# A change to a kernel

A Trainium2 kernel in raw Bass. Each change is traced through the code before it is run; then its result is given, and at the end why.

## The inputs

From the reference program:

~~~python
D_MODEL = 1024
BATCH = 1
SEQ = 512
DEPTH = 1
CHUNK = 64
Q_BLOCK = 128
MEM_LEN = 256
MIX_WIDTH = D_MODEL
FOX_WIDTH = MIX_WIDTH // 2
FOX_HEAD_DIM = 64
FOX_HEADS = FOX_WIDTH // FOX_HEAD_DIM
GLA_WIDTH = MIX_WIDTH - FOX_WIDTH
GLA_HEADS = 4
GLA_VALUE_DIM = GLA_WIDTH // GLA_HEADS
GLA_KEY_DIM = GLA_VALUE_DIM // 2
GLA_KEY_WIDTH = GLA_HEADS * GLA_KEY_DIM
GLA_GATE_RANK = 16
GLA_TAU = 16.0
XATTN_HEADS = 4
XATTN_HEAD_DIM = D_MODEL // XATTN_HEADS
D_FF = 4 * D_MODEL
EPS = 1e-6
IN_SIZES = (FOX_WIDTH, FOX_WIDTH, FOX_WIDTH, FOX_HEADS,
            GLA_KEY_WIDTH, GLA_KEY_WIDTH, GLA_WIDTH, GLA_GATE_RANK, GLA_WIDTH)
IN_WIDTH = sum(IN_SIZES)
HEAD_DIM = 64
DA_HEADS = 8
DA_V_DIM = 2 * HEAD_DIM
NSA_HEADS = 16
NSA_GROUPS = 2
NSA_HPG = NSA_HEADS // NSA_GROUPS
CMP_BLOCK = 32
CMP_STRIDE = 16
CMP_HIDDEN = 256
SLC_BLOCK = 64
SLC_TOPN = 16
WIN = 512
SLC_Q_BLOCK = 64
D_FF_2 = 2816
ROPE_THETA = 10000.0
NEG_INF = -1e30
FORCE_SCORE = 1e9
NSA_GATE_W = 3 * NSA_HEADS
def setup_inputs(seed=0):
    out = dict(first_inputs(seed))
    for name, value in second_inputs(seed + 1).items():
        if name != "x":
            out[name + "_2"] = value
    return out
def setup_inputs(seed=0):
    import zlib
    import numpy as np
    out = dict(_drawn_inputs(seed))
    spreads = {}
    factors = {'norm_mix_g': 2.891,
     'fox_b_f': 3.05,
     'fox_q_norm_g': 8.0,
     'fox_k_norm_g': 8.0,
     'gla_b_gate': 8.0,
     'gla_out_norm_g': 6.88,
     'norm_xattn_g': 8.0,
     'norm_mem_g': 8.0,
     'xattn_q_norm_g': 8.0,
     'xattn_k_norm_g': 8.0,
     'norm_mlp_g': 3.374,
     'ffn1_norm_2': 4.391,
     'mix_norm_2': 3.837,
     'da_head_norm_2': 35.056,
     'cmp_pos_2': 24.956,
     'ffn2_norm_2': 13.514}
    for name, (base, spread) in spreads.items():
        noise = np.random.default_rng([zlib.crc32(name.encode()), seed]).standard_normal(out[name].shape)
        drawn = base * np.exp(spread * noise) if base else spread * noise
        out[name] = __import__('jax').numpy.asarray(drawn.astype(out[name].dtype))
    for name, factor in factors.items():
        out[name] = (out[name] * factor).astype(out[name].dtype)
    return out
~~~

## The kernel

This version passes the check below. Parts that the changes do not touch are left out, as marked.

~~~python
from contextlib import ExitStack
import numpy as np
import concourse.bass as bass
from concourse import mybir
ALU = mybir.AluOpType
ACT = mybir.ActivationFunctionType
F32 = mybir.dt.float32
F32R = mybir.dt.float32r
AX = mybir.AxisListType
PART = 128
T, M, D = 512, 256, 1024
KT = D // PART
PC = 256
QT = T // PART
HALF = 64
D_FF, D_FF2 = 4096, 2816
CMP_L, CMP_S = 32, 16
NCMP = (T - CMP_L) // CMP_S + 1
# ... lines 19 to 23 left out
W1_COL, at = {}, 0
# ... lines 25 to 27 left out
W2_COL, at = {}, 0
# ... lines 29 to 31 left out
P0, at = {}, 0
# ... lines 33 to 40 left out
P = {name_: P0["mix2"] + n_ for n_, name_ in enumerate(SEQ)}
# ... lines 42 to 50 left out
ROWS, at = {}, 0
# ... lines 52 to 86 left out
    parts, where, at = [], {}, 0
# ... lines 88 to 119 left out
CONSTS, CAT = constants()
# ... lines 121 to 136 left out
def build(nc, d, out):
    ctx = ExitStack()
    with ctx:
        def sb(name, shape, dt=F32):
            return ctx.enter_context(nc.sbuf_tensor(name, shape, dt))
        def sem(name):
            return ctx.enter_context(nc.semaphore(name))
        h = sb("h", [PART, KT, T])
        xh = sb("xh", [PART, KT, T], F32R)
        xl = sb("xl", [PART, KT, T], F32R)
        ah = sb("ah", [PART, KT, T], F32R)
        al = sb("al", [PART, KT, T], F32R)
        raw = sb("raw", [PART, 2, KT, PC])
        wh = sb("wh", [PART, 2, KT, PC], F32R)
        wl = sb("wl", [PART, 2, KT, PC], F32R)
        cst = sb("cst", [PART, CONSTS.shape[1]])
# ... lines 153 to 163 left out
        N_rs = sb("N_rs", [PART, T])
# ... lines 165 to 170 left out
        arena = sb("arena", [PART, AW])
# ... lines 172 to 190 left out
        ps = [bank("score0"), bank("score1")]
        pt = [bank("turned0"), bank("turned1")]
        po = [bank("mix0"), bank("mix1")]
        def c_(name, n, rows=PART):
            return cst[0:rows, CAT[name]:CAT[name] + n]
        ident = c_("ident", PART)
# ... lines 197 to 200 left out
        ld_const, ld_early, ld_gain, ld_mem, ld_late = sem("ld_const"), sem("ld_early"), sem("ld_gain"), sem("ld_mem"), sem("ld_late")
        ld_x = [sem("ld_x" + str(n)) for n in range(5)]
        X_LOAD = [0, 1, 2, 2, 3, 3, 4, 4]
        ld_f, f_hi, f_lo = sem("ld_f"), sem("f_hi"), sem("f_lo")
        ld_h = [sem("ld_h" + str(n)) for n in range(2)]
        raw_in = [sem("raw_in0"), sem("raw_in1")]
        hi_done, conv_done = sem("hi_done"), sem("conv_done")
        hi_half, lo_half = [sem("hi_half0"), sem("hi_half1")], sem("lo_half")
        lin_done = sem("lin_done")
        lin_freed = [sem("lin_freed0"), sem("lin_freed1")]
        nm_sq, nm_ac, nm_mm, nm_std, nm_rs, nm_dg, nm_bc, nm_rb, nm_hi, nm_lo = (
            sem("nm_" + n) for n in ("sq", "ac", "mm", "std", "rs", "dg", "bc", "rb", "hi", "lo"))
        mm_sq, mm_ac, mm_mm, mm_std, mm_rs, mm_dg, mm_bc, mm_rb, mm_hi, mm_lo, mm_x = (
            sem("mm_" + n) for n in ("sq", "ac", "mm", "std", "rs", "dg", "bc", "rb", "hi", "lo", "x"))
        sm_done, sm_z = sem("sm_done"), sem("sm_z")
        hn_sq, hn_mm, hn_v, hn_std, hn_t, hn_c, hn_b, hn_out = (sem("hn_" + n) for n in ("sq", "mm", "v", "std", "t", "c", "b", "out"))
        hn_x, hn_hi, hn_lo = sem("hn_x"), sem("hn_hi"), sem("hn_lo")
        xn_sq, xn_mm, xn_std, xn_rs, xn_out = (sem("xn_" + n) for n in ("sq", "mm", "std", "rs", "out"))
        xq_r, xq_ms, xq_std, xq_v, xa_m = sem("xq_r"), sem("xq_ms"), sem("xq_std"), sem("xq_v"), sem("xa_m")
        ls_a, ls_v = sem("ls_a"), sem("ls_v")
        at_s, at_m, at_p = ([sem(f"at_{n}{a}") for a in range(2)] for n in "smp")
        at_n, at_t, at_pt, at_o, at_r, at_cf, at_sc = (sem("at_" + n) for n in ("n", "t", "pt", "o", "r", "cf", "sc"))
        cs_a, cs_m, cs_s = sem("cs_a"), sem("cs_m"), sem("cs_s")
        fin_n, fin_ss, fin_std, fin_rs = sem("fin_n"), sem("fin_ss"), sem("fin_std"), sem("fin_rs")
        gr_in = sem("gr_in")
        fin_t, fin_g, fin_hi, fin_read = sem("fin_t"), sem("fin_g"), sem("fin_hi"), sem("fin_read")
        rp_in = [sem("rp_in0"), sem("rp_in1")]
        rp_a, rp_c, rp_d, rp_s = sem("rp_a"), sem("rp_c"), sem("rp_d"), sem("rp_s")
        gl_g, gl_z, gl_y, gl_f, gl_a, gl_at, gl_i, gl_s, gl_oi, gl_on = (
# ... lines 230 to 235 stand in the diff
        vt_t, vt_c, ht_s, cs_r, gt_t, gt_c = sem("vt_t"), sem("vt_c"), sem("ht_s"), sem("cs_r"), sem("gt_t"), sem("gt_c")
        gt_s, gt_v = sem("gt_s"), sem("gt_v")
        zero_s = sem("zero_s")
        out_t, out_d = sem("out_t"), sem("out_d")
        e_half, e_add, e_sq, e_ac = sem("e_half"), sem("e_add"), sem("e_sq"), sem("e_ac")
        out_c = [sem("out_c" + str(t)) for t in range(QT)]
        lp_in = arena[:, 16000:16000 + 4 * HALF].rearrange("p (a n) -> p a n", a=4)
        A = Arena()
# ... lines 244 to 247 left out
        A = Arena()
        SM, PB, PTs = A(2, T), A(2, 2, T), A(2, T)
        att_end = A.at
        A = Arena(1024)
        A(T)
        X_h1, X_h2, X_std, X_inv, X_rs = (A(QT, 16) for _ in range(5))
        A = Arena(3072)
        H_sq = A(2, T)
        X_l = SM[0:16, 0, :]
        A = Arena(att_end)
# ... lines 258 to 267 left out
        A = Arena(16300)
        G_dec = A(2, T // HALF)
        A = Arena()
        G_kn, G_at, G_S, G_sq = A(2, 2 * PART), A(2, 2, 2 * HALF), A(2, PART), A(4, PART)
        A = Arena(2048)
# ... lines 273 to 277 left out
        A = Arena(att_end)
        A = Arena(att_end + 2 * T)
        M_sq, M_acc, M_dg = A(2, M), A(M), A(2, PART)
        N_rsm = M_sq[:, 0, :]
        A = Arena(att_end)
# ... lines 283 to 286 left out
        A = Arena(16316)
        C_r2, C_ms, C_inv, C_rq, C_nrq = A(QT), A(QT), A(QT), A(4 * QT), A(4 * QT)
        A = Arena(N_end)
        E_t, E_u = A(2, T), A(2, T)
        A = Arena(att_end)
        S_kd, S_v = A(2, 2, T), A(2, QT, PART)
        S_kc, S_vc = A(2, 2 * CKEY), A(2, 2, 2 * HALF)
        S_gate = A(QT, 48)
        mix2_at = A.at
        D_q, D_k, D_V = [], [], []
        for slot in range(2):
            if slot:
                D_on = A(2, QT, PART)
            D_q.append(A(2, T))
            D_k.append(A(2, T))
            D_V.append(A(QT, PC))
        D_t = A(2, T)
        assert A.at <= AW, A.at
# ... lines 305 to 311 stand in the diff
        A = Arena(mix2_at)
        S_qr, S_q0, S_sg = A(2, T), A(2, T), A(2, T)
# ... lines 314 to 321 stand in the diff
        w_out, w_out2 = tiles(d["w_out"]), tiles(d["w_out_2"][0])
        xwq, xwkv, xwo = tiles(d["xattn_wq"]), tiles(d["xattn_wkv"]), tiles(d["xattn_wo"])
        mw1, mw2 = tiles(d["mlp_w1"]), tiles(d["mlp_w2"])
        ffw = {n: tuple(tiles(d[f"{n}_{w}_2"][0]) for w in ("w1", "w3", "w2")) for n in ("ffn1", "ffn2")}
# ... lines 326 to 331 left out
        def _(sp):
            sp.dma_start(gT[:], d["gains"]).then_inc(ld_gain, 16)
            sp.dma_start(raw[:, 0, :, 0:SMALL], d["small"]).then_inc(raw_in[0], 16)
# ... lines 335 to 338 left out
            def first_panel(half, signal):
                ks = slice(half * KT // 2, (half + 1) * KT // 2)
                sp.dma_start(raw[:, P0["fqk"] % 2, ks, :], w_in[:, ks, W1_COL["fq"]:W1_COL["fq"] + PC]).then_inc(signal, 16)
# ... lines 342 to 345 left out
            def load(p, s, src):
                if not (isinstance(p, int) and p < 2):
                    sp.wait_ge(conv_done, p - 1)
                sp.dma_start(raw[:, s, 0:src.shape[1], 0:src.shape[2]], src).then_inc(raw_in[s], 16)
            def run(p0, n, w, col, rows=KT):
                if n <= 2:
                    for j in range(n):
                        load(p0 + j, (p0 + j) % 2, w[:, 0:rows, col + j * PC:col + (j + 1) * PC])
                    return
                for i in range(0, n // 2):
                    for j in range(2):
                        load(i * 2 + (p0 + j), (p0 + j) % 2, w[:, 0:rows, bass.ds(i * (2 * PC) + (col + j * PC), PC)])
            sp.dma_start(cst[:, 0:EARLY], d["consts"][:, 0:EARLY]).then_inc(ld_early, 16)
# ... lines 359 to 362 left out
            sp.dma_start(cst[:, EARLY:], d["consts"][:, EARLY:]).then_inc(ld_const, 16)
# ... lines 364 to 411 left out
            def swap(n, dst, raw):
                if n >= 2:
                    sp.wait_ge(rp_d, n - 1)
                for b in range(4):
                    sp.dma_start(dst[32 * b:32 * b + 32, :], raw[32 * (b ^ 1):32 * (b ^ 1) + 32, :]).then_inc(rp_in[n % 2], 16)
# ... lines 417 to 452 left out
        def _(pe):
            pe.sem_inc(fin_t, FINIT)
            def product(o, w, x, first, last):
                nc.tensor.matmul(o, w[0], x[0], start=first, stop=False)
                nc.tensor.matmul(o, w[0], x[1], start=False, stop=False)
                return nc.tensor.matmul(o, w[1], x[0], start=False, stop=last)
            def begin(p, c):
                pe.wait_ge(lin_freed[c], freed(p))
            def panel_t(p, s, act, n=T, kt=KT, each=None, at={}):
                pe.wait_ge(conv_done, p + 1)
                for c in range(2):
# ... lines 464 to 472 left out
                    mm.then_inc(lin_done, 1)
            def panel_n(p, s, act, tiles_=((0, 1), (2, 3)), at={}):
                pe.wait_ge(conv_done, p + 1)
                for c in range(2):
# ... lines 477 to 484 left out
                    mm.then_inc(lin_done, 1)
# ... lines 486 to 506 left out
            def spread_mem():
                pe.wait_ge(mm_dg, 1)
                nc.tensor.matmul(po[1][:, M:2 * M], ones, M_dg.rearrange("p a b -> p (a b)"), start=True, stop=True).then_inc(mm_bc, 1)
# ... lines 510 to 535 left out
            def run(steps):
                for _ in steps:
                    pass
# ... lines 539 to 806 left out
            def chunks_paired(p, act, pairs, each):
                pe.wait_ge(conv_done, p + 1)
                for c in range(2):
                    begin(p, c)
                for ks in pairs:
                    yield
                    for k in ks:
                        each(k)
                        for c in range(2):
                            cols = slice(c * PART, (c + 1) * PART)
                            mm = product(pl[c][:, :], (wh[:, p % 2, k, cols], wl[:, p % 2, k, cols]), (act[0][:, k, :], act[1][:, k, :]), k == 0, k == KT - 1)
                            if k == KT - 1:
                                mm.then_inc(lin_done, 1)
# ... lines 820 to 879 left out
            for u in range(2):
                tok = slice(u * 2 * PART, (u + 1) * 2 * PART)
                pe.wait_ge(fin_read, F0["xa"] + 6 + u + 1)
                for k in (6, 7):
                    for c in range(2):
                        p, cols = P0["xo"], slice(c * PART, (c + 1) * PART)
                        mm = product(pl[c][:, tok], (wh[:, p % 2, k, cols], wl[:, p % 2, k, cols]), (ah[:, k, tok], al[:, k, tok]), False, u == 1 and k == KT - 1)
                        if u and k == KT - 1:
                            mm.then_inc(lin_done, 1)
# ... lines 889 to 912 left out
            panel_t(p, p % 2, X, each=normed("mix2"), at={(1, 0): lambda: sums("mix2"), (1, 3): lambda: spread("mix2")})
            panel_t(P["kv1"], P["kv1"] % 2, X)
# ... lines 915 to 926 stand in the diff
                for br in range(2):
                    pe.wait_ge(lin_freed[1], freed(P[f"kv{br + 1}"]) + 1)
                    for t in range(QT):
                        mm = nc.tensor.transpose(pt[br][:, t * PART:(t + 1) * PART], S_vT[:, br, t * PART:(t + 1) * PART], ident)
                    mm.then_inc(vt_t, 1)
            def compress(a, part):
                q = P[f"cmp{2 * a + part}"]
# ... lines 934 to 945 stand in the diff
                pe.wait_ge(ht_s, 2)
                for a in range(2):
                    for c in range(2):
                        mm = nc.tensor.transpose(pt[1][:, (2 * a + c) * 2 * NCMP:(2 * a + c + 1) * 2 * NCMP], S_hT[0:2 * NCMP, a, c * PART:(c + 1) * PART],
                                                 cst[0:2 * NCMP, CAT["ident"]:CAT["ident"] + 2 * NCMP])
                mm.then_inc(vt_t, 1)
                yield
# ... lines 953 to 958 stand in the diff
                for g in range(2):
                    for c in range(2):
                        mm = nc.tensor.matmul(po[1][0:NCMP, g * HALF:(g + 1) * HALF], S_h1[:, 1, c, g * NCMP:(g + 1) * NCMP], S_w2v[:, c, :],
# ... lines 962 to 966 left out
            def da_panels(it, at={}, after_q=None, after_k=None):
                yield from chunks(P[f"q{it}"], X, at)
                if after_q:
                    after_q()
                yield from chunks(P[f"k{it}"], X)
                if after_k:
                    after_k()
                yield from chunks_n(P[f"v{it}"], X)
            def da(it):
                sl = it % 2
                def pair(pieces, first):
# ... lines 978 to 982 left out
                    def mix():
# ... lines 984 to 986 left out
                        for pr, t, col in pieces:
                            for b in range(t + 1):
                                mm = nc.tensor.matmul(po[pr][:, t * PART:(t + 1) * PART], PTs[:, 0, col + b * PART:col + (b + 1) * PART],
# ... lines 990 to 996 left out
                for pr in range(2):
                    for t in range(QT):
                        mm = nc.tensor.transpose(po[pr][:, t * PART:(t + 1) * PART], D_on[:, pr, t, :], ident)
                    mm.then_inc(fin_t, 1)
# ... lines 1001 to 1007 stand in the diff
                yield "da0"
                for it in range(1, 4):
                    yield from da_panels(it)
# ... lines 1011 to 1060 left out
            pe.wait_ge(conv_done, p + 1)
            for ks in (range(6), range(6, KT)):
                for c in range(2):
# ... lines 1064 to 1069 left out
                    if k == KT - 1:
                        mm.then_inc(lin_done, 1)
# ... lines 1072 to 1075 left out
            pe.wait_ge(conv_done, p + 1)
# ... lines 1077 to 1079 left out
            mm.then_inc(lin_done, 1)
            begin(p, 1)
            for u in range(2):
# ... lines 1083 to 1087 left out
                mm.then_inc(lin_done if u else e_half, 1)
# ... lines 1089 to 1112 left out
        def _(act):
            act.sem_inc(fin_hi, FINIT)
            act.sem_inc(ml_hi, 2)
            def conv(p):
# ... lines 1117 to 1119 left out
                if p >= 3:
                    act.wait_ge(lin_done, p * 2 - 2)
                nc.scalar.activation(wh[:, p % 2], raw[:, p % 2], ACT.Copy).then_inc(hi_done, 1)
            def hi(p, c):
                cols = slice(c * PART, (c + 1) * PART)
                act.wait_ge(raw_in[p % 2], landed(p))
                act.wait_ge(lin_done, 2 * (p - 2) + (2 if c or p - 2 in TOKEN else 1))
                nc.scalar.activation(wh[:, p % 2, :, cols], raw[:, p % 2, :, cols], ACT.Copy).then_inc(hi_half[c], 1)
            def tile(p, c):
                act.wait_ge(lin_done, p * 2 + (c + 1))
# ... lines 1130 to 1134 left out
            def conv_small():
                act.wait_ge(raw_in[0], landed(0))
                nc.scalar.activation(sm_h, raw[:, 0, :, 0:SMALL], ACT.Copy).then_inc(hi_done, 1)
# ... lines 1138 to 1150 left out
            def spread(name):
                act.wait_ge(nm_bc, SPREADS[name] + 1)
                nc.scalar.activation(N_rs[:], pt[0][:, :], ACT.Copy).then_inc(nm_rb, 1)
# ... lines 1154 to 1168 left out
            def attend(U, pgs, steps, scale=None, done={}):
                n = len(pgs)
                for s in range(steps):
                    for last, *outs in done.get(s, []):
                        act.wait_ge(at_o, U + last + 1)
                        for F, dst, pr in outs:
                            nc.scalar.activation(dst, po[pr][:, :], ACT.Copy).then_inc(fin_hi, 1)
# ... lines 1176 to 1197 left out
            def run(steps):
                for _ in steps:
                    pass
# ... lines 1201 to 1319 left out
            def panels():
# ... lines 1321 to 1350 left out
                nc.scalar.activation(std4[:, 0:2], po[0][:, M:M + 2], ACT.Sqrt, bias=eps, scale=1.0 / D).then_inc(mm_std, 1)
# ... lines 1352 to 1354 left out
                nc.scalar.activation(N_rsm, po[1][:, M:2 * M], ACT.Copy).then_inc(mm_rb, 1)
# ... lines 1356 to 1391 left out
            def gla():
# ... lines 1393 to 1398 left out
                for n in range(2 * QT):
# ... lines 1400 to 1402 left out
                    nc.scalar.activation(G_O[tk, n // 2, :], pt[c][tk, :], ACT.Copy).then_inc(gl_on, 1)
# ... lines 1404 to 1411 left out
                for hd in range(4):
# ... lines 1413 to 1415 left out
                    nc.scalar.activation(ah[:, 4 + hd, :], G_r[:, hd, :], ACT.Copy).then_inc(fin_hi, 1)
# ... lines 1417 to 1428 left out
            def root(j, n):
# ... lines 1430 to 1432 left out
                nc.scalar.activation(C_std[:, j % 2, 0:n], po[j % 2][:, 0:n], ACT.Sqrt, bias=eps, scale=1.0 / M).then_inc(xn_std, 1)
# ... lines 1434 to 1461 left out
            def xa():
                U = U0["xa"]
                group = {s: g for g, s in enumerate(XA_STEP)}
                for s in range(XA_STEP[-1] + 4):
                    if s - 3 in group:
# ... lines 1467 to 1469 left out
                        nc.scalar.activation(ah[:, 2 * hd:2 * hd + 2, u * M:(u + 1) * M], po[g % 2].rearrange("p (a n) -> p a n", a=2), ACT.Copy).then_inc(fin_hi, 1)
# ... lines 1471 to 1492 left out
            for r in range(0, D_FF // D):
                for j in range(4):
                    for c in range(2):
# ... lines 1496 to 1501 left out
                        nc.scalar.activation(ah[:, k, :], E_u[:, c, :], ACT.Copy).then_inc(ml_hi, 1)
# ... lines 1503 to 1506 left out
            def gated(p, dst, j):
# ... lines 1508 to 1511 left out
                for c in range(2):
                    act.wait_ge(lin_freed[c], p + 2)
                    nc.scalar.activation(dst[:, 2 * j + c, :], E_u[:, c, :], ACT.Copy).then_inc(ml_hi, 1)
# ... lines 1515 to 1528 left out
            def gates(p0):
                for i in range(0, 4):
# ... lines 1531 to 1534 left out
                    if i == 3:
                        act.wait_ge(lin_done, 2 * (p0 + 7))
                        for k in range(KT):
                            act.wait_ge(mg_t, 2 + k + 1)
                            nc.scalar.activation(xh[:, k, :], S_mg[:, k, :], ACT.Copy).then_inc(mg_hi, 1)
# ... lines 1540 to 1542 left out
            act.wait_ge(lin_done, 2 * p - 2)
            nc.scalar.activation(wh[:, p % 2, :, 0:48], raw[:, p % 2, :, 0:48], ACT.Copy).then_inc(hi_done, 1)
            def high_blocks(a):
                for j in (2 * a, 2 * a + 1):
                    act.wait_ge(cb_f, j + 1)
                    nc.scalar.activation(B_h[a][:, :, j % 2, :], S_bf[:, j % 2, 0:16 * NCMP].rearrange("p (j n) -> p j n", j=16), ACT.Copy).then_inc(cb_hi, 1)
            high_blocks(0)
            evac(P["kv1"], 0, S_kraw[:, 0, :])
# ... lines 1551 to 1556 stand in the diff
                hi(P["cmp0"], c)
            evac(P["kv2"], 0, S_kraw[:, 1, :])
            for c in range(2):
                hi(P["q0"], c)
            def copy_values():
                for br in range(2):
                    act.wait_ge(vt_t, br + 1)
# ... lines 1564 to 1573 stand in the diff
                yield
                act.wait_ge(cb_o, 1)
                act.wait_ge(zero_s, 2)
                for a in range(2):
                    half = slice(a * HALF, (a + 1) * HALF)
                    op = nc.scalar.activation(S_kc[half, :, a * CKEY:a * CKEY + NCMP], po[0][half, 0:2 * NCMP].rearrange("p (g n) -> p g n", g=2), ACT.Copy)
                op.then_inc(cb_k, 1)
                act.wait_ge(cb_o, 2)
                for n in range(4):
                    op = nc.scalar.activation(S_vc[n * CKEY:n * CKEY + NCMP, :, n // 2, n % 2 * HALF:(n % 2 + 1) * HALF],
                                              po[1][0:NCMP, 0:2 * HALF].rearrange("p (g n) -> p g n", g=2), ACT.Copy)
# ... lines 1585 to 1615 stand in the diff
                hi(k + 2, 1)
# ... lines 1617 to 1622 stand in the diff
                yield
                yield
                token_rows(v, 1, lambda t: D_V[s][:, t, :], rsc, (2, 3))
                hi(v + 2, 0)
            def da(it):
                def squares(pr):
                    for t in range(QT):
                        op = nc.scalar.activation(D_on[:, pr, t, :], po[pr][:, t * PART:(t + 1) * PART], ACT.Square,
# ... lines 1631 to 1642 left out
                yield
                for pr in range(2):
                    act.wait_ge(fin_t, FT0["da"] + it * 2 + pr + 1)
# ... lines 1646 to 1656 stand in the diff
                    yield
                    if it == 0 and n == 0:
                        hi(p + 1, 1)
# ... lines 1660 to 1731 left out
            for t in range(QT):
# ... lines 1733 to 1736 left out
                nc.scalar.activation(O_nat[:, t, 0:512], (ps[0], po[0], pt[1], pl[0])[t][:, :], ACT.Copy, scale=rsc[:, t:t + 1]).then_inc(out_c[t], 1)
        @block.vector
        def _(dve):
# ... lines 1740 to 1748 left out
            def tile(p, c):
                dve.wait_ge(lin_done, p * 2 + (c + 1))
            def conv(p):
# ... lines 1752 to 1754 left out
                nc.vector.tensor_tensor(wl[:, p % 2], raw[:, p % 2], wh[:, p % 2].bitcast(F32), ALU.subtract).then_inc(conv_done, 1)
            def lo(p, c):
                cols = slice(c * PART, (c + 1) * PART)
                dve.wait_ge(hi_half[c], HALVED[p] + 1)
                nc.vector.tensor_tensor(wl[:, p % 2, :, cols], raw[:, p % 2, :, cols], wh[:, p % 2, :, cols].bitcast(F32),
                                        ALU.subtract).then_inc(conv_done if c else lo_half, 1)
            def low(dst, full, hi, done):
                nc.vector.tensor_tensor(dst, full, hi.bitcast(F32), ALU.subtract).then_inc(done, 1)
            def accumulate(name, k):
# ... lines 1764 to 1767 left out
                nc.vector.tensor_tensor(N_acc, N_sq[:, 0, :] if k == 1 else N_acc, N_sq[:, k % 2, :], ALU.add).then_inc(nm_ac, 1)
            def norm_low(name, gain, k):
                dve.wait_ge(nm_hi, 8 * NORM[name] + k + 1)
                hi, lo = (ah, al) if name == "ffn2" else (xh, xl)
                nc.vector.scalar_tensor_tensor(lo[:, k, :], h[:, k, :], gcol(gain, k), hi[:, k, :].bitcast(F32), ALU.mult, ALU.subtract).then_inc(nm_lo, 1)
# ... lines 1773 to 1796 left out
            def add(p, c, hk, scale):
                tile(p, c)
                if scale == 1.0:
                    nc.vector.tensor_tensor(hk, pl[c][:, :], hk, ALU.add).then_inc(lin_freed[c], 1)
                else:
                    nc.vector.scalar_tensor_tensor(hk, pl[c][:, :], scale, hk, ALU.mult, ALU.add).then_inc(lin_freed[c], 1)
# ... lines 1803 to 1820 left out
            def run(steps):
                for _ in steps:
                    pass
# ... lines 1824 to 1863 left out
            nc.vector.tensor_tensor(sm_l, raw[:, 0, :, 0:SMALL], sm_h.bitcast(F32), ALU.subtract).then_inc(conv_done, 1)
# ... lines 1865 to 2141 left out
            def xa():
                U = U0["xa"]
                group = {s: g for g, s in enumerate(XA_STEP)}
                def most(g):
                    hd, u = g // 2, g % 2
                    dve.wait_ge(at_s[0], U + g + 1)
                    if u == 0:
# ... lines 2149 to 2151 left out
                        nc.vector.tensor_tensor(C_ms, ps[0][:, M:M + QT], C_r2, ALU.mult).then_inc(xq_ms, 1)
                    for a in range(2):
# ... lines 2154 to 2156 left out
                        nc.vector.tensor_tensor_reduce(out=SM[:, a, 0:M], in0=ps[a][:, 0:M], in1=causal[:, 0:M], scale=-float(M) ** -0.5, scalar=BIG,
                                                       op0=ALU.add, op1=ALU.min, accum_out=negm[:, at:at + 1]).then_inc(xa_m, 1)
# ... lines 2159 to 2195 left out
            def mlp(r):
                for j in range(4):
                    for c in range(2):
# ... lines 2199 to 2201 left out
                        nc.vector.scalar_tensor_tensor(E_t[:, c, :], pl[c][:, :], 0.0, N_rs[:], ALU.max, ALU.mult).then_inc(lin_freed[c], 1)
# ... lines 2203 to 2210 left out
            def gated(p, m, j, dst):
                for c in range(2):
                    scaled(p, c, E_t[:, c, :])
                for c in range(2):
                    dve.wait_ge(ml_s, m - ML_S0 + c + 1)
                    nc.vector.tensor_tensor(E_t[:, c, :], E_t[:, c, :], N_rs[:], ALU.mult).then_inc(ml_e, 1)
# ... lines 2217 to 2239 left out
            nc.vector.tensor_tensor(N_dg, ident.unsqueeze(1).to_broadcast([PART, QT, PART]), rsc[:].unsqueeze(2).to_broadcast([PART, QT, PART]),
# ... lines 2241 to 2243 left out
            cos, sin = c_("cos", T), c_("sin", T)
            def rope(n, out, raw, swapped):
                dve.wait_ge(rp_in[n % 2], 64 * (n // 2 + 1))
                nc.vector.tensor_tensor(swapped, swapped, sin, ALU.mult).then_inc(rp_a, 1)
                nc.vector.tensor_tensor(out, raw, cos, ALU.mult).then_inc(rp_c, 1)
                dve.wait_ge(rp_a, n + 1)
                dve.wait_ge(rp_c, n + 1)
                nc.vector.tensor_tensor(out, out, swapped, ALU.add).then_inc(rp_d, 1)
            p = P["kv0"]
            for a in range(2):
                tile(p, a)
                for g in range(2):
                    r = slice(g * HALF, (g + 1) * HALF)
                    nc.vector.tensor_tensor(S_x2[0:HALF, 2 * a + g, :], pl[a][r, :], N_rs[r, :], ALU.mult)
                    op = nc.vector.tensor_tensor(S_x2[HALF:PART, 2 * a + g, 0:T - 1], pl[a][r, 1:T], N_rs[r, 1:T], ALU.mult)
# ... lines 2259 to 2265 stand in the diff
                    j = 2 * a + g
                    if j >= 2:
                        dve.wait_ge(cb_lo, j - 1)
                    src = bass.AP(S_x2.tensor, S_x2.offset + j * T, [list(S_x2.ap[0]), [2, 16], [CMP_S, NCMP]])
                    pos = gT[:, ROWS["cmp_pos_2"] + a * 16:ROWS["cmp_pos_2"] + (a + 1) * 16].unsqueeze(2).to_broadcast([PART, 16, NCMP])
                    bf = S_bf[:, g, 0:16 * NCMP].rearrange("p (j n) -> p j n", j=16)
                    nc.vector.tensor_tensor(bf, src, pos, ALU.add).then_inc(cb_f, 1)
                    dve.wait_ge(cb_hi, j + 1)
                    low(B_l[a][:, :, g, :], bf, B_h[a][:, :, g, :], cb_lo)
            blocks(0)
            lo(P["kv2"], 0)
            scaled(P["kv1"], 1, S_vT[:, 0, :])
            lo(P["kv2"], 1)
            blocks(1)
# ... lines 2280 to 2287 stand in the diff
            scaled(P["kv2"], 1, S_vT[:, 1, :])
            lo(P["q0"], 1)
            dve.wait_ge(rp_s, 1)
            def rope_branches():
                nc.vector.memset(S_kc, 0.0)
                nc.vector.memset(S_vc, 0.0).then_inc(zero_s, 2)
# ... lines 2294 to 2308 stand in the diff
                lo(q + 1, 0)
                yield
                lo(q + 1, 1)
                if half_q:
                    half_q()
                yield
                lo(q + 2, 0)
                yield
                if it == 0:
                    lo(k, 1)
                    lo(k + 1, 0)
# ... lines 2320 to 2325 stand in the diff
                lo(k + 2, 0)
                yield
                if it == 0:
                    lo(v, 1)
                    lo(v + 1, 0)
                if after_q:
                    after_q()
                rope(n + 2, D_k[s][:, 0, :], D_k[s][:, 0, :], D_t[:, 0, :])
                yield
                lo(v + 1, 1)
                yield
                rope(n + 3, D_k[s][:, 1, :], D_k[s][:, 1, :], D_t[:, 1, :])
                yield
                yield
            def minus(pieces):
                parts = causal_parts(pieces)
                def share(j, u):
# ... lines 2343 to 2352 left out
                    for m, (col, nk, _) in enumerate(parts):
                        p = PB[:, j % 2, 0, col:col + nk]
                        op = nc.vector.scalar_tensor_tensor(p, PB[:, j % 2, 1, col:col + nk], coef[:, lo + 2 * m + 1:lo + 2 * m + 2], p, ALU.mult, ALU.add)
                    return op
                return share
            def da(it):
# ... lines 2359 to 2366 left out
                for pr in range(2):
                    op = nc.vector.tensor_tensor(D_on[:, pr], po[pr][:, :].rearrange("p (t n) -> p t n", t=QT),
                                                 hinv[:, QT * pr:QT * (pr + 1)].unsqueeze(2).to_broadcast([PART, QT, PART]), ALU.mult)
                op.then_inc(fin_rs, 1)
                yield
                for pr in range(2):
                    k = it * 2 + pr
# ... lines 2374 to 2382 stand in the diff
            def rope_ns(it, c):
                if it == 0:
                    dve.wait_ge(at_o, U0["da"] + 3 * NC)
# ... lines 2386 to 2455 left out
            def cmp_pair(it):
                g, e = it // 2, it % 2
                def top(s, a):
# ... lines 2459 to 2469 left out
                    nc.vector.tensor_tensor(sm, sm, cmpm, ALU.add).then_inc(cs_a, 1)
# ... lines 2471 to 2474 left out
                def share(j, u):
                    w = QT * 2 * CKEY
                    for a in range(2):
                        nc.vector.tensor_reduce(rsum[:, 32 + 8 * a:40 + 8 * a], PB[:, j % 2, a, 0:w].rearrange("p (u k) -> p u k", k=CKEY),
                                                AX.X, ALU.add).then_inc(cs_s, 1)
# ... lines 2480 to 2526 left out
            def merge(p0, adds):
                for i in range(0, 4):
# ... lines 2529 to 2533 left out
                    for c in range(2):
# ... lines 2535 to 2541 left out
                        if adds:
                            dve.wait_ge(lin_freed[c], p + 1)
                            nc.vector.tensor_tensor(mg, mg, SM[:, c, :], ALU.add).then_inc(mg_t, 1)
# ... lines 2545 to 2550 left out
            def end_add(u):
# ... lines 2552 to 2556 left out
                nc.vector.scalar_tensor_tensor(h[:, KT - 1, tok], pl[1 - u][:, 0:2 * PART], 0.5, h[:, KT - 1, tok], ALU.mult, ALU.add).then_inc(e_add, 1)
            def end_sum(u):
# ... lines 2559 to 2562 left out
                nc.vector.tensor_tensor(N_acc[:, tok], N_acc[:, tok], N_sq[:, 1, tok], ALU.add).then_inc(e_ac, 1)
# ... lines 2564 to 2571 left out
            for t in range(QT):
# ... lines 2573 to 2576 left out
                nc.vector.tensor_scalar(O_nat[:, t, 512:D], (ps[1], po[1], pl[1], pt[0])[t][:, :], rsc[:, t:t + 1], None, ALU.mult).then_inc(out_c[t], 1)
# ... lines 2578 to 2597 left out
~~~

## The check

Each version is built for the chip and then run in the instruction-level simulator with its race detector on. The run must end, and the outputs must be finite and agree with the reference within bounds. A version can fail by a data race, a semaphore race, a deadlock, NaN or inf, wrong values, a read of memory that it has not written, or a refusal by the build. The simulator fills memory that was never written with NaN and refuses most reads of bytes that still belong to an earlier tile.

## Change 1, to the kernel above

~~~diff
--- before.py
+++ after.py
@@ -230,6 +230,7 @@
             sem("gl_" + n) for n in ("g", "z", "y", "f", "a", "at", "i", "s", "oi", "on"))
         ml_u, ml_hi, ml_lo, ml_s, ml_e = sem("ml_u"), sem("ml_hi"), sem("ml_lo"), sem("ml_s"), sem("ml_e")
         lam_s, lam_p, lam_d = sem("lam_s"), sem("lam_p"), sem("lam_d")
+        hd_l, hd_s = sem("hd_l"), sem("hd_s")
         mg_sg, mg_e, mg_t, mg_hi, mg_lo = sem("mg_sg"), sem("mg_e"), sem("mg_t"), sem("mg_hi"), sem("mg_lo")
         cb_f, cb_hi, cb_lo, cb_o, cb_k = (sem("cb_" + n) for n in ("f", "hi", "lo", "o", "k"))
         kd = sem("kd")
@@ -305,7 +306,7 @@
         S_x2 = arena[:, D_q[1].offset % AW:D_q[1].offset % AW + 4 * T].rearrange("p (a n) -> p a n", a=4)
         S_bf, S_kr, S_kraw, S_vT = SM, PTs, PB[:, 0], PB[:, 1]
         S_gT = D_on[:, 0].rearrange("p a n -> p (a n)")
-        S_hT = S_gT.rearrange("p (a n) -> p a n", a=2)
+        S_hT = D_on[:, 1].rearrange("p a n -> p (a n)").rearrange("p (a n) -> p a n", a=2)
         w2_at = D_V[1].offset % AW
         A = Arena(w2_at)
         S_w2k, S_w2v, S_h1 = A(2, PART), A(2, HALF), A(2, 2, 2 * NCMP)
@@ -314,8 +315,8 @@
         S_q = [S_q0, A(2, T)]
         S_mg = A(KT, T)
         assert A.at <= AW, A.at
-        B_h, B_l = ([x[:, 2 * a:2 * a + 2, :].rearrange("p a b -> p (a b)")[:, 0:16 * 2 * NCMP].rearrange("p (j g n) -> p j g n", j=16, g=2)
-                     for a in range(2)] for x in (ah, al))
+        B_x = [x[:, 4:8, :].rearrange("p a b -> p (a b)").rearrange("p (j n) -> p j n", j=16) for x in (ah, al)]
+        B_h, B_l = ([b[:, :, at:at + 2 * NCMP].rearrange("p j (g n) -> p j g n", g=2) for b in B_x] for at in (0, HALF))
         def tiles(w):
             return w.rearrange("(q p) n -> p q n", p=PART)
         w_in, w_in2 = tiles(d["w_in"]), tiles(d["w_in_2"][0])
@@ -915,12 +916,16 @@
             q = P["gate"]
             pe.wait_ge(conv_done, q + 1)
             for k in range(KT):
-                mm = product(po[0][0:48, :], (wh[:, q % 2, k, 0:48], wl[:, q % 2, k, 0:48]), (xh[:, k, :], xl[:, k, :]), k == 0, k == KT - 1)
+                if k:
+                    nc.tensor.matmul(po[0][0:48, :], wh[:, q % 2, k, 0:48], xl[:, k, :], start=False, stop=False)
+                mm = nc.tensor.matmul(po[0][0:HALF + 48, :], wh[:, q % 2, k, 0:HALF + 48], xh[:, k, :], start=k == 0, stop=k == KT - 1)
+                if k == 0:
+                    nc.tensor.matmul(po[0][0:48, :], wh[:, q % 2, k, 0:48], xl[:, k, :], start=False, stop=False)
             mm.then_inc(lin_done, 2)
             def turn_gates():
                 pe.wait_ge(gt_s, 1)
                 for t in range(QT):
-                    mm = nc.tensor.transpose(ps[1][:, t * 48:(t + 1) * 48], S_gT[0:48, t * PART:(t + 1) * PART], cst[0:48, CAT["ident"]:CAT["ident"] + 48])
+                    mm = nc.tensor.transpose(po[0][:, t * 48:(t + 1) * 48], S_gT[0:48, t * PART:(t + 1) * PART], cst[0:48, CAT["ident"]:CAT["ident"] + 48])
                 mm.then_inc(gt_t, 1)
             panel_t(P["kv2"], P["kv2"] % 2, X)
             def turn_values():
@@ -934,12 +939,14 @@
                 pe.wait_ge(conv_done, q + 1)
                 if part == 0:
                     pe.wait_ge(cb_lo, 2 * a + 2)
-                    if a:
-                        pe.wait_ge(gt_c, 1)
+                both = HALF + 2 * NCMP
                 for k in range(KT):
                     j = part * KT + k
-                    mm = product(ps[a][0:2 * NCMP, 0:PC], tuple(x[a][:, j].rearrange("p g n -> p (g n)") for x in (B_h, B_l)),
-                                 (wh[:, q % 2, k, :], wl[:, q % 2, k, :]), j == 0, j == 15)
+                    if j:
+                        nc.tensor.matmul(ps[a][0:2 * NCMP, 0:PC], B_x[a][:, j, 0:2 * NCMP], wl[:, q % 2, k, :], start=False, stop=False)
+                    mm = nc.tensor.matmul(ps[a][0:both, 0:PC], B_x[a][:, j, 0:both], wh[:, q % 2, k, :], start=j == 0, stop=j == 15)
+                    if j == 0:
+                        nc.tensor.matmul(ps[a][0:2 * NCMP, 0:PC], B_x[a][:, j, 0:2 * NCMP], wl[:, q % 2, k, :], start=False, stop=False)
                 mm.then_inc(lin_done, 2)
             def compress_end():
                 yield
@@ -953,6 +960,7 @@
                 yield
                 pe.wait_ge(vt_c, 3)
                 pe.wait_ge(ld_late, 16 * 6)
+                pe.wait_ge(gt_c, 1)
                 for c in range(2):
                     mm = nc.tensor.matmul(po[0][:, 0:2 * NCMP], S_w2k[:, c, :], S_h1[:, 0, c, :], start=(c == 0), stop=(c == 1))
                 mm.then_inc(cb_o, 1)
@@ -1001,7 +1009,11 @@
                 yield
                 yield
             compress(0, 0)
-            run(da_panels(0, {(0, 1): turn_values, (1, 1): turn_gates}, lambda: compress(0, 1), lambda: compress(1, 0)))
+            def between_k_and_v():
+                compress(1, 0)
+                turn_values()
+                turn_gates()
+            run(da_panels(0, {}, lambda: compress(0, 1), between_k_and_v))
             compress(1, 1)
             def panels():
                 yield "cmp"
@@ -1551,6 +1563,8 @@
             hi(P["kv2"], 0)
             hi(P["kv2"], 1)
             high_blocks(1)
+            tile(p, 0)
+            nc.scalar.activation(S_gT[0:48, :], po[0][HALF:HALF + 48, :], ACT.Copy).then_inc(hd_l, 1)
             act.wait_ge(gt_v, 1)
             nc.scalar.activation(S_gT[0:48, :], S_gT[0:48, :], ACT.Sigmoid).then_inc(gt_s, 1)
             for c in range(2):
@@ -1564,10 +1578,13 @@
                     nc.scalar.activation(S_v[:, br].rearrange("p a n -> p (a n)"), pt[br][:, :], ACT.Copy).then_inc(vt_c, 1)
             def copy_gates():
                 act.wait_ge(gt_t, 1)
-                nc.scalar.activation(S_gate.rearrange("p a n -> p (a n)"), ps[1][:, 0:QT * 48], ACT.Copy).then_inc(gt_c, 1)
+                nc.scalar.activation(S_gate.rearrange("p a n -> p (a n)"), po[0][:, 0:QT * 48], ACT.Copy).then_inc(gt_c, 1)
+            def hidden_low(a):
+                act.wait_ge(lin_done, 2 * P[f"cmp{2 * a + 1}"] + 2)
+                nc.scalar.activation(S_hT[0:2 * NCMP, a, :], ps[a][HALF:HALF + 2 * NCMP, 0:PC], ACT.Copy).then_inc(hd_l, 1)
             def hidden(a):
-                act.wait_ge(lin_done, 2 * P[f"cmp{2 * a + 1}"] + 2)
-                nc.scalar.activation(S_hT[0:2 * NCMP, a, :], ps[a][0:2 * NCMP, 0:PC], ACT.Gelu_apprx_tanh).then_inc(ht_s, 1)
+                act.wait_ge(hd_s, a + 2)
+                nc.scalar.activation(S_hT[0:2 * NCMP, a, :], S_hT[0:2 * NCMP, a, :], ACT.Gelu_apprx_tanh).then_inc(ht_s, 1)
             def compress_end():
                 act.wait_ge(vt_t, 3)
                 nc.scalar.activation(S_h1.rearrange("p a c n -> p (a c n)"), pt[1][:, 0:8 * NCMP], ACT.Copy).then_inc(vt_c, 1)
@@ -1585,31 +1602,30 @@
                 op.then_inc(cb_k, 1)
                 yield
                 yield
-            def da_panels(it, half_q=None, end_q=None, after_q=None):
+            def da_panels(it):
                 q, k, v, s = P[f"q{it}"], P[f"k{it}"], P[f"v{it}"], it % 2
                 yield
                 hi(q + 1, 1)
                 yield
-                if half_q:
-                    half_q()
                 if it:
                     act.wait_ge(at_o, it * NC + U0["da"] - NC)
                 evac(q, 0, D_q[s][:, 0, :])
                 hi(q + 2, 0)
                 yield
                 yield
-                if end_q:
-                    end_q()
                 evac(q, 1, D_q[s][:, 1, :])
                 hi(q + 2, 1)
-                if after_q:
-                    after_q()
+                if it == 0:
+                    hi(k + 1, 0)
                 yield
                 if it == 0:
                     hi(k + 1, 1)
+                    hidden_low(0)
                 yield
                 evac(k, 0, D_k[s][:, 0, :])
                 hi(k + 2, 0)
+                if it == 0:
+                    hidden(0)
                 yield
                 yield
                 evac(k, 1, D_k[s][:, 1, :])
@@ -1617,6 +1633,8 @@
                 if it == 0:
                     hi(v + 1, 0)
                     hi(v + 1, 1)
+                    copy_values()
+                    copy_gates()
                 yield
                 yield
                 token_rows(v, 0, lambda t: D_V[s][:, t, :], rsc, (0, 1))
@@ -1646,11 +1664,11 @@
                     nc.scalar.activation(ah[:, it * 2 + pr, :], po[pr][:, :], ACT.Identity, scale=gcol("da_head_norm_2", it * 2 + pr)).then_inc(fin_hi, 1)
                 yield
             hi(P["cmp1"], 0)
-            run(da_panels(0, copy_values, copy_gates, lambda: hi(P["cmp2"], 0)))
-            hidden(0)
+            run(da_panels(0))
             hi(P["q1"], 1)
+            hidden_low(1)
+            hidden(1)
             hi(P["k1"], 0)
-            hidden(1)
             def nq_panel(it, parts=2):
                 p = P[f"nq{it}"]
                 for n in range(parts):
@@ -2259,7 +2277,7 @@
                 op.then_inc(lin_freed[a], 1)
             g = P["gate"]
             dve.wait_ge(hi_done, whole(g) + 1)
-            nc.vector.tensor_tensor(wl[:, g % 2, :, 0:48], raw[:, g % 2, :, 0:48], wh[:, g % 2, :, 0:48].bitcast(F32), ALU.subtract).then_inc(conv_done, 1)
+            nc.vector.tensor_tensor(wh[:, g % 2, :, HALF:HALF + 48], raw[:, g % 2, :, 0:48], wh[:, g % 2, :, 0:48].bitcast(F32), ALU.subtract).then_inc(conv_done, 1)
             def blocks(a):
                 dve.wait_ge(lin_freed[a], freed(P["kv0"]) + 1)
                 for g in range(2):
@@ -2280,8 +2298,10 @@
             for table in (cos, sin):
                 op = nc.vector.tensor_tensor(table, table, N_rs[:], ALU.mult)
             op.then_inc(rp_s, 1)
-            tile(g, 0)
-            nc.vector.tensor_tensor(S_gT[0:48, :], po[0][0:48, :], N_rs[0:48, :], ALU.mult).then_inc(gt_v, 1)
+            dve.wait_ge(hd_l, 1)
+            nc.vector.tensor_tensor(S_gT[0:48, :], po[0][0:48, :], S_gT[0:48, :], ALU.add).then_inc(hd_s, 1)
+            dve.wait_ge(hd_s, 1)
+            nc.vector.tensor_tensor(S_gT[0:48, :], S_gT[0:48, :], N_rs[0:48, :], ALU.mult).then_inc(gt_v, 1)
             for c in range(2):
                 lo(P["cmp0"], c)
             lo(P["q0"], 0)
@@ -2294,15 +2314,13 @@
                 for br in range(2):
                     rope(R0["kv"] + br, S_kr[:, br, :], S_kraw[:, br, :], D_t[:, br, :])
             def spread_keys():
-                dve.wait_ge(gt_c, 1)
-                nc.vector.tensor_scalar(S_gate[:, 0, 0:48:3], S_gate[:, 0, 0:48:3], c_("cmpany", 1), None, ALU.mult)
                 dve.wait_ge(rp_d, R0["da"])
                 for br in range(2):
                     for g in range(2):
                         for a in range(2):
                             op = nc.vector.tensor_copy(S_kd[a * HALF:(a + 1) * HALF, br, g, :], S_kr[g * HALF:(g + 1) * HALF, br, :])
                 op.then_inc(kd, 1)
-            def da_panels(it, half_q=None, after_q=None):
+            def da_panels(it, half_q=None, after_q=None, half_k=None):
                 q, k, v, s = P[f"q{it}"], P[f"k{it}"], P[f"v{it}"], it % 2
                 n = R0["da"] + 4 * it
                 yield
@@ -2320,6 +2338,8 @@
                 rope(n, D_q[s][:, 0, :], D_q[s][:, 0, :], D_t[:, 0, :])
                 yield
                 lo(k + 1, 1)
+                if half_k:
+                    half_k()
                 yield
                 rope(n + 1, D_q[s][:, 1, :], D_q[s][:, 1, :], D_t[:, 1, :])
                 yield
@@ -2374,9 +2394,15 @@
                     dve.wait_ge(fin_hi, F0["da"] + k + 1)
                     nc.vector.scalar_tensor_tensor(al[:, k, :], po[pr][:, :], gcol("da_head_norm_2", k), ah[:, k, :].bitcast(F32), ALU.mult, ALU.subtract).then_inc(fin_read, 1)
                 yield
-            run(da_panels(0, rope_branches, spread_keys))
+            def hidden_sum(a):
+                dve.wait_ge(hd_l, a + 2)
+                nc.vector.tensor_tensor(S_hT[0:2 * NCMP, a, :], ps[a][0:2 * NCMP, 0:PC], S_hT[0:2 * NCMP, a, :], ALU.add).then_inc(hd_s, 1)
+            run(da_panels(0, rope_branches, spread_keys, lambda: hidden_sum(0)))
             lo(P["q1"], 0)
+            hidden_sum(1)
             lo(P["q1"], 1)
+            dve.wait_ge(gt_c, 1)
+            nc.vector.tensor_scalar(S_gate[:, 0, 0:48:3], S_gate[:, 0, 0:48:3], c_("cmpany", 1), None, ALU.mult)
             def compress_end():
                 for _ in range(3):
                     yield
~~~

### Trace

1. The diff, in order.
- Semaphores `hd_l`, `hd_s` are added.
- `S_hT` moves from `D_on[:, 0]` to `D_on[:, 1]`.
- `B_h`, `B_l` become column ranges 0:62 and 64:126 of `B_x[a]`, in `ah[:, 4:8]` for a=0 and `al[:, 4:8]` for a=1.
- PE gate: one 112-column stationary from `wh`, plus a 48-column `xl` product. `turn_gates` goes from `ps[1]` to `po[0]`.
- PE compress: a 126-column stationary, plus the `wl` product. The `gt_c` wait moves to `compress_end`; both turns move after `compress(1, 0)`.
- ACT: copies of the upper partitions (`hd_l`); Gelu becomes in place; several calls move.
- DVE: the gate low part goes to `wh` columns 64:112; sums (`hd_s`) are added; the `S_gate` scaling moves to the end.

2. Shapes. NCMP = (512-32)//16+1 = 31, so 2*NCMP = 62 and `both` = 126. `x[:, 4:8, :]` holds 2048 elements per partition, viewed as 16 x 128, so 0:62 and 64:126 fit. `D_on[:, 1]` is 4 x 128 = 512, viewed as 2 x 256, which matches `0:PC`. It follows `D_on[:, 0]` and ends before `D_q[1]`, so `S_x2` and `S_w2k` (in `D_V[1]`) do not touch it.

3. Do unwritten columns enter a matmul? Gate columns 48:64 of `wh` are not rewritten for the gate; the earlier panels in that slot wrote full 256-column slots. They feed output rows 48:64, which nobody reads. Columns 62:64 of `B_x` hold old `ah`/`al` values from the feed-forward (`ah[:, k, :]`, every k). They feed rows 62:64, also unread. Each output row depends only on its own stationary column, so nothing leaks.

4. Gate accumulation. k=0: the wide matmul has start=True on 112 rows; by the Trainium skill's page on PSUM it clears the bank's bits over the rounded-up quadrants, here all four. It is issued first, then the `xl` product on 0:48 with start=False adds. k=3: `xl` first, then wide, both adding. k=7: the wide one is last and carries stop and `lin_done` += 2. Rows 0:48 get wh·xh + wh·xl, rows 64:112 get wl·xh: the former three products. Compress does likewise with j=0 opening and j=15 closing; part 1 starts at j=8 with no start flag, and `ps[a]` is not used between.

5. Is the DVE write to `wh` columns 64:112 ordered? It waits `hi_done` for the gate's own ACT conversion, and that waited `lin_done` 2*p-2, so the old panel's matmuls have finished. PE waits `conv_done` from the new write. The next ACT write in that slot waits the gate's `lin_done`. Ordered both ways.

6. Gate sum. ACT `tile(p, 0)`: the preceding code uses `p` for the 0:48 conversion, the gate panel, and nothing printed rebinds it. ACT copies `po[0][64:112]` to `S_gT[0:48]` (start 64, 48 partitions), `hd_l`=1. DVE waits 1, adds `po[0][0:48]`, `hd_s`=1, waits 1, multiplies, `gt_v`=1. ACT waits that and applies the sigmoid. One PSUM input per DVE instruction, and ACT and DVE never read the bank together. Before `hd_l` DVE needs only `cb_hi` and the `kv2` conversion, which ACT issues earlier, so there is no cycle.

7. `po[0]` reuse. `turn_gates` waits `gt_s`, later than both reads of the gate result. ACT copies 192 columns out with `gt_c`=1. The key matmul in `compress_end` now waits `gt_c` 1. The dropped `gt_c` wait in `compress(1, 0)` guarded `ps[1]`, which the gates no longer use. The guard moved with the bank.

8. `ah`/`al` reuse. Could PE still be reading planes 4:8? Blocks begin after the kv0 evacuation, whose `lin_done` follows every earlier matmul on the in-order PE; `cb_f` passes that to ACT, including ACT's new write into `al`. `B_l` follows `cb_hi`, and compress part 0 waits `cb_lo` 2a+2. Planes 4 to 7 are next written by `da` at it=2 and 3, far after.

9. Deadlock over the hidden sums. ACT: evac q0, hi(k0), hi(cmp2,0), hi(cmp2,1), `hidden_low(0)` (`hd_l`=2), evac(k0,0), hi(v0,0), `hidden(0)` waiting `hd_s` 2. DVE: lo(cmp1), lo(k0), lo(cmp2,0), rope of q0, lo(cmp2,1), `hidden_sum(0)` waiting `hd_l` 2. The `hidden_low(0)` input needs PE's cmp1, whose `conv_done` DVE has already given. `hidden_sum(0)` then needs nothing later on ACT. The rope before it needs a swap of q0, evacuated already. The sync queue's swap and load order is left out, but the rope and lo order around it is the old one.

10. Second sum. PE: compress(1,0), turn_values, turn_gates, v0, compress(1,1). ACT waits `vt_t` 1, 2 and `gt_t` 1 after hi(cmp3), which needs only cmp2. DVE has lo(cmp3,1) before `hidden_sum(1)`, so cmp3 can run; then `hd_l`=3, `hd_s`=3, `ht_s`=2. hi(q1,1) precedes `hidden_low(1)`, and lo(q1,0) needs only hi(q1,0). DVE's late `gt_c` wait has its increment already on the way. No cycle.

11. Counts. `hd_l` comes only from ACT and `hd_s` only from DVE, values 1, 2, 3 in program order. `hi_half[0]` keeps cmp1, k0, cmp2, v0, cmp3, q1, so `HALVED` still matches. `vt_t` is 1, 2 from values and 3 from `compress_end`.

12. Later PE writes. `ps[a]`: the DVE read precedes the Gelu, which gives `ht_s`; PE waits `ht_s` 2. `pt[1]` is copied on ACT before the Gelu as before. PE's reading of `S_vT` moved later, but attention's rewriting of `PB` follows scores that PE issues later still. The order in which `compress_end` interleaves with the first attention scores is left out.

13. `S_gate`: the scaling now follows `kd`, on DVE after `gt_c`; its consumers belong to the later branch stage, whose reading lines are left out.

14. Weighing. No fault is found. The riskiest new access is the reuse of `po[0]` by the turned gates and then by the compressed keys; `pe.wait_ge(gt_s, 1)` and the new `pe.wait_ge(gt_c, 1)` close it. The remaining doubt lies in unseen sync-queue order and `S_gate` readers. The forecast is that the version passes.

Verdict before the run: it passes the check (chance of passing: 83 in 100).

### Result

The version passed the check. It also gave the right result on a Trainium2 chip.

## Why change 1 passed

A near version failed with a data race:

~~~text
RaceCondition: Single-core race (core 0)
READ(arena) without proper synchronization with prior op WRITE(arena) which is Activation instruction #586, but this READ is only synchronized with Activation instructions through #582.
Prior Instruction I-13706 : ACT Activation wait:S[hd_s]>=2 out=[dt.float32@arena_set+11072:[[16360, 62], [1, 256]]] in=[dt.float32@arena_set+11072:[[16360, 62], [1, 256]], 0, 1, 0] func=ActivationFunctionType.Gelu_apprx_tanh  update:S[ht_s]++1
[cut]
~~~

From that version to this one:

~~~diff
--- before.py
+++ after.py
@@ -307,5 +307,5 @@
         S_bf, S_kr, S_kraw, S_vT = SM, PTs, PB[:, 0], PB[:, 1]
         S_gT = D_on[:, 0].rearrange("p a n -> p (a n)")
-        S_hT = S_gT.rearrange("p (a n) -> p a n", a=2)
+        S_hT = D_on[:, 1].rearrange("p a n -> p (a n)").rearrange("p (a n) -> p a n", a=2)
         w2_at = D_V[1].offset % AW
         A = Arena(w2_at)
~~~

The change delays `turn_gates` until after `compress(1, 0)`, so the transposes still need `S_gT[0:48, t * PART:(t + 1) * PART]` while ACT and DVE are already filling `S_hT` for a=0. The line that keeps this right is `S_hT = D_on[:, 1].rearrange(...)`: the hidden tile no longer lies on `S_gT`, which is `D_on[:, 0]`.

The near version differs only there, with `S_hT = S_gT.rearrange(...)`. Its message names the Gelu of a=0 as the unordered write (`S[hd_s]>=2`, 62 partitions by 256 columns at 11072). The reader is cut; likely it is a `turn_gates` transpose. PE there has waited `gt_s` 1 and `conv_done` for cmp2, which reaches ACT only through `hi(k + 1, 1)`. After that ACT issues `hidden_low(0)`, `evac(k, 0, ...)`, `hi(k + 2, 0)` and the Gelu: four instructions if each call is one, which fits #582 against #586.

The rule comes from the code and the message: waiting for the sigmoid through `gt_s` does not order a read against later ACT writes to the same bytes. In the passing version `S_hT` starts 512 elements further on. What the near version does on a chip is not run.

The trace in hindsight. The forecast was right, but the trace missed the place that the near version breaks. Step 2 places `S_hT` beside `S_gT` and checks its edges against `S_x2` and `S_w2k`; no step asks whether `S_gT` is still to be read when `hidden_low(0)` writes. Step 14's `po[0]` risk is real and closed by the `gt_s` and `gt_c` waits.

Step 6, "DVE needs only `cb_hi` and the `kv2` conversion": DVE also waits `hi_done` for the gate, which ACT gives earlier. Step 10, "which needs only cmp2": `hi` also waits `raw_in`. Step 12, "`pt[1]` is copied on ACT before the Gelu as before", is false for a=0: `copy_values()` now comes after `hidden(0)` and only before `hidden(1)`; PE's wait for `ht_s` 2 still covers it. None of these changes the outcome.

Steps 9, 12 and 13 leaned on left-out lines (swap and load order, attention's `PB` writes, `S_gate` readers), and step 6 on `p` not being rebound. The pass settles these doors for the simulator, and the stated chip result was right.

To carry over. When a change delays the read of a scratch tile past new writers, list every other name on those bytes and check that each writer between the old and the new read place either waits for that read or uses other bytes.
